# A change to a kernel

A Trainium2 kernel in raw Bass. Each change is traced through the code before it is run; then its result is given, and at the end why.

## The inputs

From the reference program:

~~~python
D_MODEL = 1024
BATCH = 1
SEQ = 512
DEPTH = 2
N_META = 16
GRID_W = 64
Q_BLOCK = 128
HEAD_DIM = 64
A_HEADS = D_MODEL // 256
A_VDIM = 2 * HEAD_DIM
B_HEADS = D_MODEL // 128
B_KV_HEADS = 2
C_HEADS = D_MODEL // 64
C_KV_HEADS = 2
WINDOW = 128
D_FF = 4 * D_MODEL
REL_BUCKETS = 32
REL_MAX_DIST = 128
REL_HEADS = A_HEADS + C_HEADS
ROPE_THETA = 10000.0
ROPE_AXIS_DIM = HEAD_DIM // 2
EPS = 1e-6
NEG_INF = -1e30
N_EVEN = (DEPTH + 1) // 2
N_ODD = DEPTH // 2
A_Q = A_HEADS * 2 * HEAD_DIM
A_K = A_HEADS * 2 * HEAD_DIM
A_V = A_HEADS * A_VDIM
B_Q = B_HEADS * HEAD_DIM
B_K = B_KV_HEADS * HEAD_DIM
B_V = B_KV_HEADS * HEAD_DIM
EVEN_SPLITS = (A_Q, A_Q + A_K, A_Q + A_K + A_V, A_Q + A_K + A_V + B_Q, A_Q + A_K + A_V + B_Q + B_K)
EVEN_IN = A_Q + A_K + A_V + B_Q + B_K + B_V
EVEN_MIX = A_HEADS * A_VDIM + B_HEADS * HEAD_DIM
C_Q = C_HEADS * HEAD_DIM
C_K = C_KV_HEADS * HEAD_DIM
ODD_SPLITS = (C_Q, C_Q + C_K)
ODD_IN = C_Q + 2 * C_K
ODD_MIX = C_HEADS * HEAD_DIM
def setup_inputs(seed=0):
    out = dict(first_inputs(seed))
    for name, value in second_inputs(seed + 1).items():
        if name != "x":
            out[name + "_2"] = value
    return out
def setup_inputs(seed=0):
    import zlib
    import numpy as np
    out = dict(_drawn_inputs(seed))
    spreads = {}
    factors = {'qk_norm': 8.0,
     'sinks': 8.0,
     'g_mix_2': 3.339,
     'a_re_2': 200.0,
     'a_im_2': 77.696,
     'log_dt_2': 95.704,
     'b_re_2': 148.32,
     'b_im_2': 155.528,
     'c_re_2': 154.752,
     'c_im_2': 137.104,
     'g_ffn_2': 3.1}
    for name, (base, spread) in spreads.items():
        noise = np.random.default_rng([zlib.crc32(name.encode()), seed]).standard_normal(out[name].shape)
        drawn = base * np.exp(spread * noise) if base else spread * noise
        out[name] = __import__('jax').numpy.asarray(drawn.astype(out[name].dtype))
    for name, factor in factors.items():
        out[name] = (out[name] * factor).astype(out[name].dtype)
    return out
~~~

## The kernel

This version passes the check below. Parts that the changes do not touch are left out, as marked.

~~~python
from contextlib import ExitStack, contextmanager
import math
import numpy as np
import concourse.bass as bass
from concourse import mybir
F32 = mybir.dt.float32
F32R = mybir.dt.float32r
I32 = mybir.dt.int32
ALU = mybir.AluOpType
ACT = mybir.ActivationFunctionType
AX_X = mybir.AxisListType.X
ds = bass.ds
P = 128
D_MODEL = 1024
SEQ = 512
N_META = 16
LEN = SEQ + N_META
# ... lines 18 to 40 left out
CHUNK = 8
# ... lines 42 to 50 left out
def shape_constants():
# ... lines 52 to 63 left out
    rows = np.concatenate([np.repeat(np.arange(8), 64), np.zeros(N_META)]).astype(np.float32)
# ... lines 65 to 80 left out
    def __init__(self, eng, sems, split=False):
        self.split = split
        self.eng, self.sems, self.n, self.i, self.per = eng, sems, {}, None, {}
    def at(self, name, back=0):
        v = self.n.get(name, 0) - back
        assert v > 0, name
        if self.i is None or not self.per.get(name, 0):
            return v
        v = self.i * self.per[name] + v
        if self.split:
            v = self.eng.to_reg(v)
            self.eng.wait_ge(self.sems[name], 1)
        return v
    def due(self, name, back=0):
        return self.n.get(name, 0) > back
    def up(self, name, by=1):
        self.saw(name, by)
        return by
# ... lines 99 to 102 left out
        before = dict(self.n)
# ... lines 104 to 123 left out
    def __init__(self, name, step, steps, body, peel=0, tail=0, order=None, **more):
        self.order = order
        self.name, self.step, self.steps, self.body, self.peel = name, step, steps, body, peel
# ... lines 127 to 136 left out
        at = self.peel * self.body
# ... lines 138 to 152 left out
def transposed_blocks_program(nc, a, out):
# ... lines 154 to 224 left out
    with ctx:
        def sb(stack, name, shape, dt=F32):
            return stack.enter_context(nc.sbuf_tensor(name, shape, dt))[tuple(slice(None) for _ in shape)]
# ... lines 228 to 275 left out
        with ExitStack() as s:
# ... lines 277 to 279 left out
            rows = sb(s, "rows", [P, P])
# ... lines 281 to 289 left out
        with ExitStack() as s:
            sb(s, "pad_s", [P, 34 * LEN])
            c_in = sb(s, "c_in", [P, 2, 4, 2, 64])
            pw_re = sb(s, "pw_re", [P, 16, CHUNK, 16])
            pw_im = sb(s, "pw_im", [P, 16, CHUNK, 16])
            tmp_s = sb(s, "tmp_s", [P, 2, 8, CHUNK, 16])
            pwt = sb(s, "pwt", [P, 2, 4 * P])
# ... lines 297 to 300 left out
            ct = sb(s, "ct", [P, 3, 16, 16])
            a_n = sb(s, "a_n", [P, 2, 16, CHUNK + 1])
            kern = sb(s, "kern", [P, 512])
# ... lines 304 to 343 left out
        def over(words, *tensors):
            with ExitStack() as s:
                sb(s, "pad_" + tensors[0][0], [P, words])
                return [sb(s, *t) for t in tensors]
        with ExitStack() as s:
            att_hi = sb(s, "att_hi", [P, 4, SEQ], F32R)
            att_lo = sb(s, "att_lo", [P, 4, SEQ], F32R)
        bb, = over(34 * LEN, ("bb", [P, 2, 16, 16]))
# ... lines 352 to 357 stand in the diff
        sincos, = over(AT_ROT, ("sincos", [32, 2, SEQ]))
        gtmp, = over(AT_ROT, ("gtmp", [P, 2, 2, SEQ]))
        y_hi, y_lo = over(AT_ENDS, ("y_hi", [P, 4, SEQ], F32R), ("y_lo", [P, 4, SEQ], F32R))
        y_t, = over(AT_SCAN, ("y_t", [P, 2, 2 * SEQ]))
        lse_t, = over(AT_SCAN, ("lse_t", [4, 8, SEQ]))
        share_lo, share_hi = over(AT_SCAN, ("share_lo", [4, 3, SEQ], F32R), ("share_hi", [4, 3, SEQ], F32R))
        sel_r, = over(AT_SCAN + 7 * SEQ, ("sel_r", [4, 4, P], F32R))
        y_in, = over(AT_U + 4 * SEQ, ("y_in", [P, 2, 2 * SEQ]))
        mix_ssm, = over(AT_U, ("mix_ssm", [P, DT, SEQ]))
# ... lines 367 to 377 left out
        both = ctx.enter_context(nc.psum_tensor("tps", [P, 2, 512], F32))[:, :, :]
        tps = [both[:, b, :] for b in range(2)]
        ops_ = [ctx.enter_context(nc.psum_tensor(f"ops{b}", [P, 512], F32))[:, :] for b in range(2)]
# ... lines 381 to 389 left out
        sems = {n: ctx.enter_context(nc.semaphore(n)) for n in (
            "raw0", "raw1", "raw2", "raw3",
            "hi", "lo",
            "unit_used",
            "full0", "full1",
            "stored0", "stored1",
# ... lines 396 to 441 left out
        class Pair:
            joint = False
            def turned_metas(self, bank):
                first, n = (1 if self.differ else 0), (1 if self.differ or self.joint else 2)
                at = (1 + first) * self.nq
                rows = 2 * N_META if self.joint else N_META
# ... lines 448 to 545 left out
        C_PAIRS, WINDOWS, at = [], [], 0
# ... lines 547 to 586 left out
        def result(T, kind=""):
            b = take(T, kind)
            T.saw(f"{kind}full{b}")
            return b
        def others(T, kind=""):
            b = take(T, kind)
            T.saw(f"{kind}full{b}")
            T.saw(f"{kind}stored{b}")
            return b
# ... lines 596 to 773 left out
        def _(pe):
            T = start(pe)
            mm = nc.tensor.matmul
            def open_(kind=""):
                b = take(T, kind)
                if T.due(f"{kind}stored{b}"):
                    pe.wait_ge(sems[f"{kind}stored{b}"], T.at(f"{kind}stored{b}"))
                return b
            def close(ins, b, kind=""):
                ins.then_inc(sems[f"{kind}full{b}"], T.up(f"{kind}full{b}"))
                T.saw(f"{kind}stored{b}")
# ... lines 785 to 794 left out
            def unit_in_parts(width):
                x_hi, x_lo = hn_hi, hn_lo
                spans = [(0, 0, 0, SEQ)] if width == SEQ else [(0, LEAD, 0, HALF), (1, 512, HALF, HALF)]
                banks, got = [], []
# ... lines 799 to 812 left out
            def unit_ahead(src, parts, wait_for):
# ... lines 814 to 816 left out
                def part_of(n):
                    if n == 0:
                        begun.part, begun.b = next_weights(), open_()
                    if n in wait_for:
                        b = (T.ring["o_"] - 2) % 2
                        pe.wait_ge(sems[f"o_stored{b}"], T.at(f"o_stored{b}"))
# ... lines 823 to 900 left out
            def transposes(kind, pairs):
                b = open_(kind)
                for out, x, k in pairs:
                    t = (tps if kind == "t_" else ops_)[b]
                    ins = nc.tensor.transpose(out(t), x, ident[k:k + x.shape[0], k:k + x.shape[0]])
                close(ins, b, kind)
            def attend(pairs, metaT, fill, drain):
# ... lines 908 to 933 left out
                def turn(s):
# ... lines 935 to 943 left out
                    if not p.wide:
# ... lines 945 to 947 left out
                        for x, to in zip(columns, half_places(p)):
                            for r in range(2):
                                rows = slice(64 * r, 64 * r + 64)
# ... lines 951 to 973 left out
                    b, last = p.b if p.wide else open_("o_"), len(p.tiles[0])
# ... lines 975 to 1030 left out
            def turn_next(k):
                if k + 3 < DT:
                    turn_x(k + 3)
                if k == 6:
                    T.saw("vec_in", 8 * 16)
                    pe.wait_ge(sems["vec_in"], T.at("vec_in"))
                    transposes("t_", [(lambda t: t[:, 0:67], rows[0:67, :], 0)])
            def token_stats(k):
# ... lines 1039 to 1042 left out
                b = open_("o_")
                for t in range(4):
                    ins = mm(ops_[b][:, t * P:(t + 1) * P], ones[:], diag[:, t, :], start=True, stop=True)
                close(ins, b, "o_")
                b = open_("o_")
                close(mm(ops_[b][:, 0:N_META], ones[0:N_META, :], diag_m[:], start=True, stop=True), b, "o_")
            for k in range(3):
                turn_x(k)
            def bias_products(at=(0, 512)):
# ... lines 1052 to 1054 left out
                for c in at:
                    n = min(512, N_REL - c)
                    b = open_("t_")
                    close(mm(tps[b][0:20, 0:n], table[:], onehot[:, c:c + n], start=True, stop=True), b, "t_")
# ... lines 1059 to 1061 left out
                    pe.wait_ge(sems["ssm_par"], T.at("ssm_par"))
                    T.saw("ssm_tab")
                    pe.wait_ge(sems["ssm_tab"], T.at("ssm_tab"))
                    transposes("t_", [(lambda t: t[:, 0:80], rows2[:], 0)])
                transposes("t_", [(lambda t, q=q: t[:, q * P:(q + 1) * P],
                                   c_in[:, part, q].rearrange("p a b -> p (a b)"), 0) for q in range(4)])
# ... lines 1068 to 1083 stand in the diff
                    transposes("t_", [(lambda t, q=q: t[:, q * P:(q + 1) * P],
                                       pw[:, 4 * n + q].rearrange("p a b -> p (a b)"), 0) for q in range(4)])
            H_LO = ("h_lo", DT)
            first_stats, second_stats = (lambda: stats(False)), (lambda: stats(True))
            def tokens_first(qkv, tiles):
                for v in tiles:
# ... lines 1090 to 1092 left out
            def head_sums(n):
                def sums():
                    T.saw("head_square")
                    pe.wait_ge(sems["head_square"], T.at("head_square"))
                    for _, x, w in spans1(sq[:, n % 2, :]):
                        b = open_("o_")
                        close(mm(ops_[b][:, 0:w], blockones[:], x, start=True, stop=True), b, "o_")
# ... lines 1100 to 1104 left out
            def value_tokens(qkv, v):
                b = T.ring[""] % 2
                pe.wait_ge(sems[f"stored{b}"], T.at(f"stored{b}"))
                tokens_first(qkv, (v,))
            project(even_in, None, H_LO, ahead=(turn_next, token_stats), after={
                1: bias_and_sums, 2: head_sums(1), 3: head_sums(2), 4: head_sums(3), 5: head_sums(4),
                **{6 + n: lambda v=v: value_tokens(qkv_e, v) for n, v in enumerate((17, 8, 9, 10, 11))}})
            T.saw("roped")
            early = [[(0, k) for k in (0, 1, 2)], [(0, k) for k in (4, 5, 6)], [(1, k) for k in (4, 5, 6)], [(0, 3)],
                     [(1, k) for k in (0, 1, 2)]]
            begun, drain = unit_ahead(MIX["even_out"], early, (3, 4))
            attend(A_PAIRS + B_PAIRS, metaT_e, unit_in_parts(LEN), drain)
            for kind in ("o_stored0", "o_stored1"):
                pe.wait_ge(sems[kind], T.at(kind))
# ... lines 1119 to 1125 stand in the diff
                project(by_name[f"down{i}1"], None, ("hidden_lo", MLP_HALF))
            mlp(0)
            project(odd_kv, None, H_LO, first_stats)
            project(odd_q, None, after={0: lambda: value_tokens(qkv_o, 9)})
            T.saw("kswap_in", 32)
            pe.wait_ge(sems["kswap_in"], T.at("kswap_in"))
# ... lines 1132 to 1137 left out
            def chunk_ends():
# ... lines 1139 to 1142 left out
                for ri, kind in ((0, "t_"), (1, "o_")):
                    for f in range(2):
                        b = open_(kind)
                        bank = (tps, ops_)[ri][b]
                        for g in range(16 * f, 16 * f + 16):
                            j, r0 = g // 2, 64 * (g % 2)
                            c = (j % 8) * N_CHUNK
                            ins = mm(bank[r0:r0 + 64, c:c + N_CHUNK], ends_w[:, ri, j, r0:r0 + 64],
                                     u_chunk[:, g, :], start=True, stop=True)
                        close(ins, b, kind)
            def ssm_outputs(half):
# ... lines 1154 to 1158 left out
                banks = open_("o_"), open_("o_")
                for w in range(4):
                    quads = [(odd, f, 16 * f + 8 * half + 2 * w + odd) for odd in range(2) for f in range(2)]
                    def out(odd, f):
                        return ops_[banks[odd]][64 * f:64 * f + 64, w * P:(w + 1) * P]
                    for odd, f, g in quads:
                        mm(out(odd, f).rearrange("p (j c) -> p j c", c=16), u_chunk[:, g, :], toe_in[:, :, g, :],
# ... lines 1166 to 1297 left out
            def turn_result(k):
                T.saw("result")
                pe.wait_ge(sems["result"], T.at("result"))
# ... lines 1301 to 1351 left out
        def _(act):
# ... lines 1353 to 1359 left out
            def next_hi(within):
# ... lines 1361 to 1372 left out
                fn(w_hi[:, n % 2], raw[:, n % 4], ACT.Copy).then_inc(sems["hi"], T.up("hi"))
# ... lines 1374 to 1419 left out
            def norm_tile(m, n, g0, second):
                v = real if second else (lambda t: t)
                fn(tile(hr_hi if second else hn_hi, m), v(tile(h, m)), ACT.Copy, scale=col(gains, m + g0)).then_inc(
# ... lines 1423 to 1427 left out
            def stats(second):
                for out in [real(rstd)] if second else [rstd[:, 0:HALF], rstd[:, HALF:LEN]]:
                    b = result(T, "o_")
                    act.wait_ge(sems[f"o_full{b}"], T.at(f"o_full{b}"))
                    fn(out, ops_[b][:, 0:out.shape[1]], ACT.Sqrt, bias=eps, scale=1.0 / D_MODEL).then_inc(
                        sems[f"o_stored{b}"], T.up(f"o_stored{b}"))
# ... lines 1434 to 1462 left out
            def attend(pairs, metaT):
                n, last_square, ring_0 = len(pairs), None, T.ring["o_"]
                stored_0, full_0 = (T.n.get(k, 0) for k in ("s_stored", "p_full"))
                def squares_of(s):
                    a, b = pairs[s], (ring_0 + s) % 2
                    act.wait_ge(sems[f"o_stored{b}"], T.at(f"o_stored{b}", 1))
# ... lines 1469 to 1477 left out
                def copies(s):
# ... lines 1479 to 1482 left out
                    if not p.wide:
                        at = half_places(p)[2 * k]
                        fn(metaT[0:N_META, s % 2].rearrange("p o (r q) -> p r o q", r=2),
                           both[0:N_META, :, at:at + 2 * 64].rearrange("p r (o q) -> p r o q", o=2), ACT.Copy).then_inc(
                            sems["metas"], T.up("metas"))
                        fn(probsT_f[:, s % 2, 0:2 * k, :].rearrange("p n (r q) -> p r n q", r=2),
                           both[:, :, 0:2 * k * 64].rearrange("p r (n q) -> p r n q", q=64), ACT.Copy).then_inc(
                            sems["p_stored"], T.up("p_stored"))
                        return
                    rows, which, meta = p.turned_metas(ops_[b])
                    fn(metaT[0:rows, s % 2, which, 0:p.nq], meta, ACT.Copy).then_inc(sems["metas"], T.up("metas"))
                    for a, x in p.carried(ops_[b]):
                        fn(a.mixed[0], a.part(x), ACT.Copy, scale=subln).then_inc(sems["metas"], T.up("metas"))
# ... lines 1496 to 1501 left out
                    fn(dst, src, ACT.Copy).then_inc(sems["p_stored"], T.up("p_stored"))
# ... lines 1503 to 1523 left out
            def tokens_first(vtok, places):
                for c in places:
                    b = result(T, "t_")
                    act.wait_ge(sems[f"t_full{b}"], T.at(f"t_full{b}"))
                    fn(vtok[:, 0:4, c:c + P], tps[b].rearrange("p (s q) -> p s q", q=P), ACT.Copy).then_inc(
                        sems[f"t_stored{b}"], T.up(f"t_stored{b}"))
                    b = result(T, "t_")
                    act.wait_ge(sems[f"t_full{b}"], T.at(f"t_full{b}"))
                    fn(vtok[0:N_META, 4, c:c + P], tps[b][0:N_META, 0:P], ACT.Copy).then_inc(
                        sems[f"t_stored{b}"], T.up(f"t_stored{b}"))
# ... lines 1534 to 1557 left out
            fn(w_hi[:, 0], raw[:, 0], ACT.Copy).then_inc(sems["hi"], T.up("hi"))
            b = others(T, "o_")
            act.wait_ge(sems[f"o_stored{b}"], T.at(f"o_stored{b}"))
            T.unit = 0
            for k in range(DT):
                b = others(T, "t_")
                act.wait_ge(sems[f"t_stored{b}"], T.at(f"t_stored{b}"))
                fn(hn_hi[:, k, :], h[:, k, :], ACT.Copy, scale=gains[:, k:k + 1]).then_inc(sems["h_hi"], T.up("h_hi"))
# ... lines 1566 to 1582 left out
            def token_stats():
                for out in (rstd[:, 0:SEQ], rstd[:, SEQ:LEN]):
                    b = result(T, "o_")
                    act.wait_ge(sems[f"o_full{b}"], T.at(f"o_full{b}"))
                    fn(out, ops_[b][:, 0:out.shape[1]], ACT.Copy).then_inc(sems[f"o_stored{b}"], T.up(f"o_stored{b}"))
                T.saw("rstd")
            def even_duty(m, s, t, b):
# ... lines 1590 to 1593 left out
                if 1 <= m <= 5:
# ... lines 1595 to 1598 left out
                    for c, w in ((0, HALF), (HALF, HALF)):
                        o = result(T, "o_")
                        act.wait_ge(sems[f"o_full{o}"], T.at(f"o_full{o}"))
                        fn(root_e[:, x % 2, c:c + w], ops_[o][:, 0:w], ACT.Sqrt, bias=eps,
                           scale=1.0 / 64).then_inc(sems[f"o_stored{o}"], T.up(f"o_stored{o}"))
# ... lines 1604 to 1635 left out
            def last_weights(banks):
                next_hi(False)
                T.unit += 1
                for _ in range(banks):
                    others(T, "t_")
# ... lines 1641 to 1645 left out
            def mlp(i, *more):
                for half in range(2):
                    def hidden(m, s, t, b):
# ... lines 1649 to 1652 left out
                        fn(tile((mid_hi, mr_hi)[i], m), x, ACT.Copy).then_inc(
                            sems["hidden_hi"], T.up("hidden_hi"))
                        if more and isinstance(m, int):
                            more[2 * half](m)
                    project(by_name[f"up{i}{half}"], hidden, first=None if half else (first_stats, second_stats)[i],
                            carry=True)
                    if half == 0:
# ... lines 1660 to 1666 stand in the diff
                            act.wait_ge(sems[f"ends_out{n % 2}"], T.at(f"ends_out{n % 2}"))
                        o = result(T, "t_")
                        act.wait_ge(sems[f"t_full{o}"], T.at(f"t_full{o}"))
                        fn(pwt[:, n % 2, :], tps[o][:], ACT.Copy).then_inc(
# ... lines 1671 to 1680 stand in the diff
                if m == 3:
                    for _ in range(3):
                        others(T, "t_")
                if m in (3, 5, 7, 9):
                    f, src, dst = ((ACT.Exp, 2, 3), (ACT.Exp, 4, 5), (ACT.Sin, 8, 9), (ACT.Sin, 10, 11))[m // 2 - 1]
# ... lines 1686 to 1688 left out
            def store_ca(m):
                if m == 0:
                    tables(8)
                if m == 13:
                    T.saw("ssm_tab", 3)
                    act.wait_ge(sems["ssm_tab"], T.at("ssm_tab"))
                    dma(ca_d[0], pw_re[:].rearrange("p a b c -> p (a b c)"), "ssm_out")
                    dma(ca_d[1], pw_im[:].rearrange("p a b c -> p (a b c)"), "ssm_out")
            mlp(0, parameters, tables, store_ca)
            act.wait_ge(sems["ssm_out"], T.at("ssm_out"))
            def pack_keys(m, s, t, b):
# ... lines 1700 to 1703 left out
                for at, k0, n in WINDOWS[2 * m:2 * m + 2]:
                    fn(keys_o[:, 0, at:at + LEAD_2], k_o[:, SEQ:SEQ + LEAD_2], ACT.Copy).then_inc(
                        sems["keys_packed"], T.up("keys_packed"))
                    fn(keys_o[:, 0, at + LEAD_2:at + LEAD_2 + n], k_o[:, k0:k0 + n], ACT.Copy).then_inc(
# ... lines 1708 to 1751 left out
            def copy_values(n):
                b = result(T, "t_")
                act.wait_ge(sems[f"t_full{b}"], T.at(f"t_full{b}"))
                fn(vtok_2[:, n % 2], tps[b].rearrange("p (s q) -> p s q", q=P), ACT.Copy).then_inc(
                    sems[f"t_stored{b}"], T.up(f"t_stored{b}"))
# ... lines 1757 to 1766 left out
            def copy_probs(n):
                prevs = group_keys(n)
                for x, b0 in ((0, 0), (1, 1))[0:2 if any(prevs) else 1]:
                    b = result(T, "t_")
                    act.wait_ge(sems[f"t_full{b}"], T.at(f"t_full{b}"))
                    fn(probsT_2[:, x, b0:4], tps[b][:, b0 * P:4 * P].rearrange("p (s q) -> p s q", q=P),
                       ACT.Copy).then_inc(sems[f"t_stored{b}"], T.up(f"t_stored{b}"))
            def keep_outputs(half):
                for odd in range(2):
                    b = result(T, "o_")
                    act.wait_ge(sems[f"o_full{b}"], T.at(f"o_full{b}"))
                    y = y_t[:, half, :].rearrange("p (j w e c) -> p w j e c", j=CHUNK, w=4, e=2)[:, :, :, odd, :]
                    fn(y, ops_[b].rearrange("p (w j c) -> p w j c", w=4, j=CHUNK), ACT.Copy).then_inc(
                        sems[f"o_stored{b}"], T.up(f"o_stored{b}"))
# ... lines 1781 to 1791 left out
            def round_y(half):
                for part in range(2):
                    b = result(T, "t_")
                    act.wait_ge(sems[f"t_full{b}"], T.at(f"t_full{b}"))
                    fn(by_token(y_hi, half, part), tps[b].rearrange("p (j f k) -> p j f k", j=4, f=2),
                       ACT.Copy).then_inc(sems["y_split"], T.up("y_split"))
                    T.saw("y_split")
                    T.saw(f"t_stored{b}")
            def weigh():
# ... lines 1801 to 1804 left out
                fn(sel_r[:], sel[:], ACT.Copy).then_inc(sems["sel_round"], T.up("sel_round"))
            def round_shares():
                act.wait_ge(sems["weights"], T.at("weights"))
                fn(share_hi[:], lse_t[:, 0:3, :], ACT.Copy).then_inc(sems["share_hi"], T.up("share_hi"))
            def round_attention(hd):
                T.saw("combined")
                act.wait_ge(sems["combined"], T.at("combined"))
                fn(att_hi[:, hd, :], o_2[:, 0, hd, :], ACT.Copy).then_inc(sems["mixed_hi"], T.up("mixed_hi"))
            def both_stats():
                for out, e in ((real(rstd), eps_sq), (real(sq[:, 0, :]), eps)):
                    b = result(T, "o_")
                    act.wait_ge(sems[f"o_full{b}"], T.at(f"o_full{b}"))
                    fn(out, ops_[b][:], ACT.Sqrt, bias=e, scale=1.0 / D_MODEL).then_inc(
                        sems[f"o_stored{b}"], T.up(f"o_stored{b}"))
                T.saw("rstd")
            def middle_tile(m, s, t, b):
# ... lines 1821 to 1895 left out
                if kind == "attn":
                    T.saw("gated")
                    act.wait_ge(sems["gated"], T.at("gated"))
                    fn(mixed_hi[:, n, :], G[:, 0, :], ACT.Copy).then_inc(sems["mixed_hi"], T.up("mixed_hi"))
            project(middle, middle_tile, own=[t for t, x in enumerate(MID) if x[0] == "glu_b"], first=both_stats)
            residual(out_2, 48, True)
            def ffn(m, s, t, b):
# ... lines 1903 to 1906 left out
                else:
                    T.saw("hidden_full", 2)
                    act.wait_ge(sems["hidden_full"], T.at("hidden_full"))
                    fn(tile(ffn_hi, m), G[:, 2, :], ACT.Copy).then_inc(sems["hidden_hi"], T.up("hidden_hi"))
            def round_p():
                for c in range(2):
                    b = result(T, "t_")
                    act.wait_ge(sems[f"t_full{b}"], T.at(f"t_full{b}"))
                    fn(p_hi[:, c, :], tps[b][:], ACT.Copy).then_inc(sems["p_split"], T.up("p_split"))
# ... lines 1916 to 1918 left out
            def down(m, s, t, b):
                stored(b)
                fn(tile(hr_hi, m), real(tile(h, m)), ACT.Copy).then_inc(sems["h_hi"], T.up("h_hi"))
            project(ffn_down, down)
            T.saw("sumsq")
            def keep_values():
                next_hi(False)
                T.unit += 1
                for n in range(2):
# ... lines 1928 to 1932 left out
                    fn(values_2[:, 2 * n:2 * n + 2, :], acc[b], ACT.Copy).then_inc(sems[f"stored{b}"], T.up(f"stored{b}"))
            def embed(k, b):
# ... lines 1935 to 1939 left out
                fn(out_t[:, k, :], real(h[:, k, :]), ACT.Copy, scale=gains[:, 56 + k:57 + k]).then_inc(
                    sems["result"], T.up("result"))
# ... lines 1942 to 1946 left out
            for n in range(2):
# ... lines 1948 to 1953 left out
                act.wait_ge(sems[f"o_full{o}"], T.at(f"o_full{o}"))
                fn(rstd_tok[:, 2 * n:2 * n + 2], ops_[o][:, 0:2], ACT.Sqrt, bias=eps, scale=1.0 / D_MODEL).then_inc(
                    sems[f"o_stored{o}"], T.up(f"o_stored{o}"))
# ... lines 1957 to 1959 left out
            fn(done, done, ACT.Copy, scale=rstd_tok[:, 2:3]).then_inc(sems["out_act"], T.up("out_act"))
# ... lines 1961 to 1967 left out
        def _(dve):
            T = start(dve)
            v = nc.vector
            def step(ins):
                ins.then_inc(sems["dve"], T.up("dve"))
                dve.wait_ge(sems["dve"], T.at("dve"))
# ... lines 1974 to 2000 left out
            def add_square(n, second):
# ... lines 2002 to 2005 left out
                v.tensor_tensor(r(sumsq), r(sumsq), r(sq[:, n % 2, :]), ALU.add).then_inc(
# ... lines 2007 to 2009 left out
            def stats(second):
                for _ in range(1 if second else 2):
                    b = others(T, "o_")
                    dve.wait_ge(sems[f"o_stored{b}"], T.at(f"o_stored{b}"))
# ... lines 2014 to 2034 left out
            def residual(pj, g0, second, twice=False):
# ... lines 2036 to 2039 left out
                def duty(m, s, t, b):
# ... lines 2041 to 2048 left out
                    if twice:
# ... lines 2050 to 2052 left out
                        v.tensor_tensor(sumsq2[:], sumsq2[:], sq2[:, s % 2, :], ALU.add).then_inc(
                            sems["sumsq2"], T.up("sumsq2"))
                project(pj, duty)
            def attend(pairs, last_unit):
# ... lines 2057 to 2069 left out
                def shares(s):
# ... lines 2071 to 2083 left out
                    v.scalar_tensor_tensor(S[1], S[1], st[:, 6:7], S[0], ALU.mult, ALU.add).then_inc(
                        sems["probs"], T.up("probs"))
                def outputs(s):
                    p = pairs[s]
                    b = result(T, "o_")
                    dve.wait_ge(sems[f"o_full{b}"], T.at(f"o_full{b}"))
                    if p.differ:
                        for rows, cols in p.blocks:
                            ins = v.tensor_copy(p.dest[rows], ops_[b][rows, cols])
                        ins.then_inc(sems[f"o_stored{b}"], T.up(f"o_stored{b}"))
                    else:
# ... lines 2095 to 2100 left out
                        v.tensor_tensor(lo, O, hi.bitcast(F32), ALU.subtract).then_inc(
                            sems[f"o_stored{b}"], T.up(f"o_stored{b}"))
                last_output = None
                for s in range(n + LAG + 1):
# ... lines 2105 to 2114 left out
                    if last_output and s == last_output + 2:
# ... lines 2116 to 2118 left out
                        v.tensor_tensor(dens[:, 3], dens[:, 3], dens[:, 2], ALU.add).then_inc(
# ... lines 2120 to 2132 left out
            dve.wait_ge(sems[f"o_full{b}"], T.at(f"o_full{b}"))
            v.tensor_copy(gains[:, 0:16], ops_[b][:, P:P + 16]).then_inc(sems["dve"], T.up("dve"))
            v.tensor_copy(h[:, :, SEQ:LEN], ops_[b][:, 0:P].rearrange("p (k m) -> p k m", m=N_META)).then_inc(
                sems[f"o_stored{b}"], T.up(f"o_stored{b}"))
            for k in range(DT + 2):
                if k < DT:
                    b = result(T, "t_")
                    dve.wait_ge(sems[f"t_full{b}"], T.at(f"t_full{b}"))
                    v.tensor_copy(real(h[:, k, :]), tps[b][:]).then_inc(sems[f"t_stored{b}"], T.up(f"t_stored{b}"))
# ... lines 2142 to 2150 left out
            dve.wait_ge(sems[f"t_full{b}"], T.at(f"t_full{b}"))
            v.tensor_copy(gains[:, 16:67], tps[b][:, 16:67]).then_inc(sems[f"t_stored{b}"], T.up(f"t_stored{b}"))
# ... lines 2153 to 2177 left out
            def bias_rows(at):
                for c in at:
                    n = min(512, N_REL - c)
                    b = result(T, "t_")
                    dve.wait_ge(sems[f"t_full{b}"], T.at(f"t_full{b}"))
                    v.tensor_scalar(bias_row[:, c:c + n], tps[b][0:20, 0:n], -1.0, None, ALU.mult).then_inc(
                        sems[f"t_stored{b}"], T.up(f"t_stored{b}"))
            def band_rows():
# ... lines 2186 to 2189 left out
                v.tensor_tensor(band_row[:], band_row[:], bias_row[:, REL - 255:REL + 257], ALU.add).then_inc(
# ... lines 2191 to 2230 left out
            def half_product(part, half, o, x, y, sign=1):
# ... lines 2232 to 2234 left out
                if part == 0:
# ... lines 2236 to 2239 left out
                    op = ALU.subtract if sign == 1 else ALU.add
                else:
# ... lines 2242 to 2245 left out
                    op = ALU.add if sign == 1 else ALU.subtract
                tt(o, t0, t1, op)
                yield
            def ssm_setup():
# ... lines 2250 to 2255 left out
                b = result(T, "t_")
                dve.wait_ge(sems[f"t_full{b}"], T.at(f"t_full{b}"))
                v.tensor_copy(par[:, 0:3, :], tps[b][:, 0:96].rearrange("p (a b) -> p a b", b=32)[:, :, 0:16]).then_inc(
                    sems[f"t_stored{b}"], T.up(f"t_stored{b}"))
                dve.wait_ge(sems[f"t_stored{b}"], T.at(f"t_stored{b}"))
                for ri in range(2):
                    b = result(T, "t_")
                    dve.wait_ge(sems[f"t_full{b}"], T.at(f"t_full{b}"))
                    src = tps[b].rearrange("p (t m r c) -> p t m r c", m=4, r=2, c=16)
                    for r in range(2):
                        for t in range(4):
                            kind = f"t_stored{b}" if (r, t) == (1, 3) else "dve"
                            v.tensor_copy(ct[64 * r:64 * r + 64, ri, 4 * t:4 * t + 4, :],
                                          src[64 * r:64 * r + 64, t, :, r, :]).then_inc(sems[kind], T.up(kind))
                    if ri == 0:
                        ask(v.memset(p(23), 0.0))
                        yield
# ... lines 2273 to 2278 stand in the diff
                tt(p(6), p(1), p(3), ALU.mult)
                yield
                yield
                answer()
                for _ in reduce_angle(p(6), p(7), p(8), p(10), p(9), ask):
# ... lines 2284 to 2294 left out
                step(v.tensor_scalar(p(14), a_re, -1.0, None, ALU.add))
                tt(p(15), p(0), p(0), ALU.mult)
                tt(p(16), p(1), p(1), ALU.mult)
                tt(p(15), p(15), p(16), ALU.add)
# ... lines 2299 to 2301 left out
                tt(p(16), p(16), p(17), ALU.add)
# ... lines 2303 to 2323 left out
                pw, ops = (pw_re, pw_im), 0
                for part in range(2):
                    for half in range(2):
                        for _ in half_product(part, half, pw, (mid(bb[:, 0]), mid(bb[:, 1])),
                                              (bc(re[:, :, 7::-1], 16), bc(im[:, :, 7::-1], 16))):
                            ops += 1
                            if ops in (3, 6, 9):
                                yield
                v.memset(p(23), 0.0).then_inc(sems["ssm_tab"], T.up("ssm_tab"))
                yield
                skip = sq[:, 0, 0:512]
# ... lines 2335 to 2348 stand in the diff
                for kind in ("t_full0", "t_full1"):
                    dve.wait_ge(sems[kind], T.at(kind))
                ops = 0
                for part in range(2):
                    for half in range(2):
                        for _ in half_product(part, half, pw, (mid(ct[:, 0]), mid(ct[:, 2])),
# ... lines 2355 to 2373 left out
            for _ in range(2):
                b = others(T, "o_")
                dve.wait_ge(sems[f"o_stored{b}"], T.at(f"o_stored{b}"))
# ... lines 2377 to 2380 left out
            def even_tile(m, s, t, b):
# ... lines 2382 to 2400 left out
                if 1 <= m <= 5:
                    x = m - 1
                    for _ in range(2):
                        o = others(T, "o_")
                        dve.wait_ge(sems[f"o_stored{o}"], T.at(f"o_stored{o}"))
# ... lines 2406 to 2450 left out
            def last_keys():
                T.saw("hi")
                T.saw("lo")
                for _ in range(2):
                    b = result(T, "t_")
                    dve.wait_ge(sems[f"t_full{b}"], T.at(f"t_full{b}"))
# ... lines 2457 to 2460 left out
                for b, at, n, c in ((0, LEAD, HALF, 0), (1, 512, HALF - N_META, HALF)):
                    v.tensor_tensor(k[:, N_META + c:N_META + c + n], flat_t[:, at:at + n], rstd[:, c:c + n],
                                    ALU.mult).then_inc(sems[f"t_stored{b}"], T.up(f"t_stored{b}"))
            def last_queries():
# ... lines 2465 to 2467 left out
                dve.wait_ge(sems[f"t_full{b}"], T.at(f"t_full{b}"))
                v.scalar_tensor_tensor(real(qkv_o[:, DT - 1, :]), tps[b], -SCALE_64, real(rstd), ALU.mult,
                                       ALU.mult).then_inc(sems[f"t_stored{b}"], T.up(f"t_stored{b}"))
# ... lines 2471 to 2516 left out
            dve.wait_ge(sems[f"o_stored{b}"], T.at(f"o_stored{b}"))
# ... lines 2518 to 2520 left out
            root_h = sems[f"o_stored{root_h}"], T.at(f"o_stored{root_h}")
# ... lines 2522 to 2540 left out
            def scan():
# ... lines 2542 to 2566 left out
                for ri in range(2):
                    now = S[:, ri, :, 1:, 0:n]
                    v.tensor_tensor(x0, carry[0], power[ri], ALU.mult).then_inc(sems["dve"], T.up("dve"))
# ... lines 2570 to 2618 left out
            def group_tops(n):
# ... lines 2620 to 2626 left out
                for half in range(2):
                    T.saw(f"s_full{half}")
                    dve.wait_ge(sems[f"s_full{half}"], T.at(f"s_full{half}"))
                    for b in (2 * half, 2 * half + 1):
# ... lines 2631 to 2633 left out
                        v.tensor_tensor_reduce(probs_2[:, b, 0:w], acc[half][:, 1, c:c + w], mask, 1.0, -3e38,
                                               ALU.add, ALU.max, lse[:, 0, g, hd, b:b + 1]).then_inc(
# ... lines 2636 to 2639 left out
            def group_outputs(n):
                g, hd = GROUPS_HEADS[n]
                o = result(T, "o_")
                dve.wait_ge(sems[f"o_full{o}"], T.at(f"o_full{o}"))
                v.tensor_copy(reorder(o_2[:, g, hd, :], g), reordered_rows(ops_[o], g)).then_inc(
                    sems[f"o_stored{o}"], T.up(f"o_stored{o}"))
# ... lines 2646 to 2650 left out
            def keep_ends():
                v.memset(state[:, :, :, 0:1], 0.0).then_inc(sems["dve"], T.up("dve"))
                for ri, kind in ((0, "t_"), (1, "o_")):
                    for f in range(2):
                        b = result(T, kind)
                        dve.wait_ge(sems[f"{kind}full{b}"], T.at(f"{kind}full{b}"))
                        v.tensor_copy(state[:, ri, 8 * f:8 * f + 8, 1:],
                                      (tps, ops_)[ri][b].rearrange("p (j k) -> p j k", j=8)).then_inc(
# ... lines 2659 to 2679 left out
            def rest_of_y(half):
                for part in range(2):
# ... lines 2682 to 2684 left out
                    dve.wait_ge(sems[f"t_full{b}"], T.at(f"t_full{b}"))
                    v.tensor_tensor(by_token(y_lo, half, part), tps[b].rearrange("p (j f k) -> p j f k", j=4, f=2),
                                    by_token(y_hi, half, part).bitcast(F32), ALU.subtract).then_inc(
                        sems[f"t_stored{b}"], T.up(f"t_stored{b}"))
            L = [lse_t[:, n, :] for n in range(8)]
            def keep_rows(part):
                for kind, g in (((0, 0), (0, 1)), ((0, 2), (1, 0)), ((1, 1), (1, 2)))[part]:
                    b = result(T, "t_")
                    dve.wait_ge(sems[f"t_full{b}"], T.at(f"t_full{b}"))
                    v.tensor_copy(reorder(L[3 * kind + g], g), reordered_rows(tps[b][0:4, :], g)).then_inc(
                        sems[f"t_stored{b}"], T.up(f"t_stored{b}"))
# ... lines 2696 to 2719 left out
            def combine(part):
                for n in (2 * part, 2 * part + 1):
                    hd, g = n // 3, n % 3
                    b = result(T, "o_")
                    dve.wait_ge(sems[f"o_full{b}"], T.at(f"o_full{b}"))
                    o = o_2[:, g, hd, :]
                    v.tensor_tensor(o, o, ops_[b][:], ALU.mult).then_inc(sems[f"o_stored{b}"], T.up(f"o_stored{b}"))
                    dve.wait_ge(sems[f"o_stored{b}"], T.at(f"o_stored{b}"))
# ... lines 2728 to 2739 left out
            def middle_tile(m, s, t, b):
# ... lines 2741 to 2825 left out
                if kind == "attn":
                    dve.wait_ge(sems["dve"], T.at("dve"))
                    dve.wait_ge(sems[f"stored{b}"], T.at(f"stored{b}"))
                    v.tensor_tensor(G[:, 0, :], G[:, 0, :], mix_ssm[:, n, :], ALU.add).then_inc(
# ... lines 2830 to 2855 left out
            for c in range(2):
                b = result(T, "t_")
                dve.wait_ge(sems[f"t_full{b}"], T.at(f"t_full{b}"))
                T.saw("p_split")
                dve.wait_ge(sems["p_split"], T.at("p_split"))
                v.tensor_tensor(p_lo[:, c, :], tps[b][:], p_hi[:, c, :].bitcast(F32), ALU.subtract).then_inc(
                    sems[f"t_stored{b}"], T.up(f"t_stored{b}"))
# ... lines 2863 to 2872 left out
            def keep_result(k):
                b = result(T, "t_")
                dve.wait_ge(sems[f"t_full{b}"], T.at(f"t_full{b}"))
                v.tensor_copy(out_sb[:, :, k * P:(k + 1) * P], tps[b].rearrange("p (q c) -> p q c", q=4)).then_inc(
                    sems[f"t_stored{b}"], T.up(f"t_stored{b}"))
# ... lines 2878 to 2885 left out
            def embed(k, b):
# ... lines 2887 to 2891 left out
                v.tensor_tensor(hm, hm, G, ALU.add).then_inc(sems["gated"], T.up("gated"))
# ... lines 2893 to 2897 left out
            for n in range(2):
# ... lines 2899 to 2911 left out
                dve.wait_ge(sems[f"o_stored{o}"], T.at(f"o_stored{o}"))
# ... lines 2913 to 2915 left out
                dve.wait_ge(sems[f"t_full{b}"], T.at(f"t_full{b}"))
                if n == 0:
                    dve.wait_ge(sems[f"t_stored{kept}"], T.at(f"t_stored{kept}"))
# ... lines 2919 to 2939 left out
~~~

## The check

Each version is built for the chip and then run in the instruction-level simulator with its race detector on. The run must end, and the outputs must be finite and agree with the reference within bounds. A version can fail by a data race, a semaphore race, a deadlock, NaN or inf, wrong values, a read of memory that it has not written, or a refusal by the build. The simulator fills memory that was never written with NaN and refuses most reads of bytes that still belong to an earlier tile.

## Change 1, to the kernel above

~~~diff
--- before.py
+++ after.py
@@ -352,6 +352,7 @@
         AT_O, AT_ROT, AT_ENDS, AT_SCAN, AT_U = (n * SEQ for n in (8, 24, 32, 40, 48))
         AT_U += 32
         ang, pos_i = over(AT_O, ("ang", [32, 3, SEQ]), ("pos_i", [32, SEQ], I32))
+        ct_bd, = over(34 * LEN, ("ct_bd", [P, 2, 16, 32]))
         toe_in, = over(AT_O + 4 * SEQ, ("toe_in", [P, CHUNK, 32, 16]))
         ca_re, ca_im = over(AT_ENDS, ("ca_re", [P, 16, P]), ("ca_im", [P, 16, P]))
         mixed_hi, mixed_lo = over(AT_O, ("mixed_hi", [P, DT, SEQ], F32R), ("mixed_lo", [P, DT, SEQ], F32R))
@@ -1068,16 +1069,19 @@
             def kernel_products():
                 T.saw("ssm_tab")
                 pe.wait_ge(sems["ssm_tab"], T.at("ssm_tab"))
-                banks = open_("o_"), open_("o_")
-                for g in range(32):
-                    j, r0 = g // 2, 64 * (g % 2)
-                    out = ops_[banks[g % 2]][:, 16 * j:16 * j + 16]
-                    mm(out, pw_re[r0:r0 + 64, j].rearrange("p a b -> p (a b)"), ct[r0:r0 + 64, 0, j, :],
-                       start=True, stop=False)
-                    ins = mm(out, pw_im[r0:r0 + 64, j].rearrange("p a b -> p (a b)"), ct[r0:r0 + 64, 2, j, :],
-                             start=False, stop=True)
-                    if g >= 30:
-                        close(ins, banks[g % 2], "o_")
+                b = open_("o_")
+                for r in range(4):
+                    for ri, pw in enumerate((pw_re, pw_im)):
+                        for x in range(4):
+                            j = 4 * r + x
+                            ins = mm(ops_[b][32 * x:32 * x + 32, r * P:(r + 1) * P], ct_bd[:, ri, j, :],
+                                     pw[:, j].rearrange("p a b -> p (a b)"), start=ri == 0, stop=ri == 1)
+                close(ins, b, "o_")
+            def turn_kernel():
+                b = (T.ring["o_"] - 1) % 2
+                pe.wait_ge(sems[f"o_stored{b}"], T.at(f"o_stored{b}"))
+                transposes("t_", [(lambda t, r=r: t[:, r * P:(r + 1) * P], pwt[:, 1, r * P:(r + 1) * P], 0)
+                                  for r in range(4)])
             def turn_powers(part):
                 pw = (pw_re, pw_im)[part // 2]
                 for n in range(part % 2 * 2, part % 2 * 2 + 2):
@@ -1119,7 +1123,8 @@
             project(even_out, MIX["even_out"], begun=begun)
             def mlp(i):
                 turns = {2: lambda: turn_parameters(0), 3: lambda: turn_parameters(1)}
-                tables = {4: kernel_products, **{5 + n: lambda n=n: turn_powers(n) for n in range(3)}}
+                tables = {4: kernel_products, 5: lambda: (turn_kernel(), turn_powers(0)),
+                          6: lambda: turn_powers(1), 7: lambda: turn_powers(2)}
                 project(by_name[f"up{i}0"], None, H_LO, (first_stats, second_stats)[i], {} if i else turns)
                 project(by_name[f"down{i}0"], None, ("hidden_lo", MLP_HALF), None, {} if i else tables)
                 project(by_name[f"up{i}1"], None, None, None, {} if i else {0: lambda: turn_powers(3)})
@@ -1660,7 +1665,16 @@
                         project(by_name[f"down{i}{half}"], (lambda m, s, t, b: more[1](m)) if more else None)
                     else:
                         residual(by_name[f"down{i}{half}"], (8, 40)[i], i == 1, twice=i == 1)
+            kernel_table = []
             def tables(m):
+                if m == 4:
+                    o = result(T, "o_")
+                    act.wait_ge(sems[f"o_full{o}"], T.at(f"o_full{o}"))
+                    fn(pwt[:, 1, :], ops_[o][:], ACT.Copy).then_inc(
+                        sems[f"o_stored{o}"], T.up(f"o_stored{o}"))
+                if m == 5:
+                    o = others(T, "t_")
+                    kernel_table.append((sems[f"t_stored{o}"], T.at(f"t_stored{o}")))
                 if m >= 5:
                     for n in (2 * (m - 5), 2 * (m - 5) + 1):
                         if n >= 2:
@@ -1671,10 +1685,8 @@
                             sems[f"t_stored{o}"], T.up(f"t_stored{o}"))
                         act.wait_ge(sems[f"t_stored{o}"], T.at(f"t_stored{o}"))
                         dma(ends_d[n // 4, :, n % 4 * 512:(n % 4 + 1) * 512], pwt[:, n % 2, :], f"ends_out{n % 2}")
-                if m == 5:
-                    for _ in range(2):
-                        o = others(T, "o_")
-                        act.wait_ge(sems[f"o_stored{o}"], T.at(f"o_stored{o}"))
+                if m == 6:
+                    act.wait_ge(*kernel_table[0])
                     dma(kern_d[0:P], kern[:], "ssm_out")
                     dma(kern_d[P:2 * P], zero_s[:], "ssm_out")
             def parameters(m):
@@ -2273,6 +2285,11 @@
                 dve.wait_ge(sems["t_stored0"], T.at("t_stored0"))
                 dve.wait_ge(sems["t_stored1"], T.at("t_stored1"))
                 step(v.tensor_scalar(ct[:, 2], ct[:, 1], -1.0, None, ALU.mult))
+                step(v.memset(ct_bd[:], 0.0))
+                for ri in range(2):
+                    for r in range(2):
+                        rows = slice(64 * r, 64 * r + 64)
+                        step(v.tensor_copy(ct_bd[rows, ri, :, 16 * r:16 * r + 16], ct[rows, 2 * ri]))
                 yield
                 answer()
                 ask(v.tensor_tensor(p(4), p(0), p(3), ALU.mult))
@@ -2335,14 +2352,13 @@
                 step(v.memset(skip, 0.0))
                 step(v.tensor_tensor(skip[96:128].rearrange("p (g c) -> p g c", c=16),
                                      bcm(ident[96:128, 112:128], 32), bc(d_chunk[96:128, :], 16), ALU.mult))
-                for f in range(2):
-                    o = result(T, "o_")
-                    dve.wait_ge(sems[f"o_full{o}"], T.at(f"o_full{o}"))
-                    v.tensor_tensor(kern[:].rearrange("p (j f c) -> p f j c", f=2, c=16)[:, f],
-                                    ops_[o][:, 0:256].rearrange("p (j c) -> p j c", c=16),
-                                    skip.rearrange("p (j f c) -> p f j c", f=2, c=16)[:, f], ALU.add).then_inc(
-                        sems[f"o_stored{o}"], T.up(f"o_stored{o}"))
-                for _ in range(5):
+                yield
+                others(T, "o_")
+                o = result(T, "t_")
+                dve.wait_ge(sems[f"t_full{o}"], T.at(f"t_full{o}"))
+                v.tensor_tensor(kern[:], tps[o], skip, ALU.add).then_inc(
+                    sems[f"t_stored{o}"], T.up(f"t_stored{o}"))
+                for _ in range(4):
                     yield
                 for _ in range(8):
                     others(T, "t_")
~~~

### Trace

**Step 1. The hunks in order.**
1. A new overlay `ct_bd` of shape [P, 2, 16, 32] is placed at `34 * LEN`.
2. `kernel_products` now takes one `o_` bank instead of two and multiplies `ct_bd` by `pw_re`/`pw_im`. A new `turn_kernel` transposes `pwt[:, 1]` into one `t_` bank.
3. The PE schedule in `mlp` runs `turn_kernel` ahead of `turn_powers(0)` after tile 5.
4. ACT `tables`: at m == 4 it copies the `o_` bank into `pwt[:, 1, :]`; at m == 5 it skips one `t_` bank and keeps its `t_stored` target; at m == 6 it waits on that target and stores `kern`.
5. DVE, after `ct[:, 2]`: a memset of `ct_bd` and four copies from `ct`.
6. DVE: the sum into `kern` moves one yield later, reads a `t_` bank, and one trailing yield goes away.

**Step 2. Where does `ct_bd` lie?** `over(words, ...)` enters a pad of `words` words and then the tensors, and leaves the stack. Two calls with the same first argument and no lasting allocation between them start at the same address. The neighbours are `bb, = over(34 * LEN, ("bb", [P, 2, 16, 16]))`, then the `AT_*` constants, `ang, pos_i = over(AT_O, ...)`, then `ct_bd, = over(34 * LEN, ...)`. None of these leaves anything allocated. So `bb` takes words 34\*528 = 17952 to 18463 (2\*16\*16 = 512), and `ct_bd` takes 17952 to 18975 (2\*16\*32 = 1024). `ct_bd[:, 0]` is 16\*32 = 512 words: exactly the whole of `bb`. The block `pad_s` of `34 * LEN` followed by `c_in` (2\*4\*2\*64 = 1024 words) has the same offset, so `c_in` is probably the same range too; lasting allocations in lines 304 to 343 are left out. Three questions follow: is `c_in` dead, is `bb` dead, and does `ct_bd` survive to its read?

**Step 3. `c_in`.** PE reads it in `turn_parameters`, two parts, each closed with `t_full`. DVE's loop `for ri in range(2)` waits `t_full{b}` for each part before copying into `ct`, and only afterwards comes `step(v.memset(ct_bd[:], 0.0))`. The PE reads are over before the first write. That overlap is harmless.

**Step 4. `bb` against `ct_bd`.** The printed order in `ssm_setup` on DVE is:
- (a) `step(v.memset(ct_bd[:], 0.0))` and four copies `ct_bd[rows, ri, :, 16 * r:16 * r + 16]`;
- (b) the parameter arithmetic `p(4)`, `p(6)`, `p(14)` to `p(17)`;
- (c) `half_product(part, half, pw, (mid(bb[:, 0]), mid(bb[:, 1])), ...)` for parts 0 and 1, halves 0 and 1, which reads `bb`;
- (d) `v.memset(p(23), 0.0).then_inc(sems["ssm_tab"], ...)`.

PE then does (e): `pe.wait_ge(sems["ssm_tab"], ...)` and `mm(..., ct_bd[:, ri, j, :], ...)`.

The lines that write `bb` are left out. Their place does not matter to the finding. Were `bb` written before (a), the memset and copies would destroy it, and (c) would build `pw_re` and `pw_im` out of `ct` blocks and zeros. Were it written between (a) and (c), it would replace all of `ct_bd[:, 0]`, which no printed line writes again before (e). Both readings need the same 512 words per partition to hold different tensors, with one write of `ct_bd` ahead of both.

By numbers for j = 0: `ct_bd[:, 0, 0, :]` is words 17952 to 17983. As `bb`, these are `bb[:, 0, 0, :]` and `bb[:, 0, 1, :]`. The matmul at r = 0, ri = 0, x = 0 would therefore take 32 columns of B data in place of a block diagonal of C. A middle one, j = 8, reads words 18208 to 18239, which is `bb[:, 1, 0:2, :]`. The last, j = 15, reads 18432 to 18463, the end of `bb`. All sixteen real products are affected; the imaginary half, words 18464 on, lies past `bb`.

**Step 5. What kind of failure is it?** The bytes are written and finite, so no NaN follows. In the second case PE's read comes after `ssm_tab`, which DVE raises after having consumed `bb`, so the read is ordered. A `bb` written by another engine could instead be unordered with the memset; its writer is not printed. The input factors raise `b_re_2` and `c_re_2` by about 150. `kern` feeds `kern_d` and through it the Toeplitz products, so the state-space branch could depart from the reference.

**Step 6. The remaining places: the new matmuls.** K is 128, M is 32, N is 128; outputs start at partitions 0, 32, 64, 96, which are legal column tiles. In quadrant x, `start=True` at (r, ri = 0) is followed by `start=False` at (r, ri = 1) in the same quadrant and columns, with no other start in that quadrant between. The Trainium skill's PSUM page says the flag clears one bank on the quadrants written, so earlier r columns keep their data and only lose bits. The accumulation is sound. `close` sits on the last matmul, and matmuls complete in program order.

**Step 7. The layout.** The transpose sends row 32x + 16h + c of column block r to column 128r + 32x + 16h + c = 32j + 16h + c, with j = 4r + x. That equals 16g + c for g = 2j + h, the order of `skip`. `ct_bd` takes `ct[:, 0]` and `ct[:, 2]`, the operands used before. This closes.

**Step 8. `pwt[:, 1]`.** ACT writes it at m = 4 and raises `o_stored`; `turn_kernel` waits on that. ACT rewrites it at m = 5 for n = 1, after `t_full` from the second transposes of `turn_powers(0)`, issued on PE behind `turn_kernel`. PE's order makes the earlier reads complete.

**Step 9. Rings and progress.** PE takes one `o_` and one `t_`; ACT takes `result(T, "o_")` and `others(T, "t_")`; DVE takes `others(T, "o_")` and `result(T, "t_")`. The three counts agree. `turn_powers(0)` on its second bank needs DVE's `t_stored`, so DVE must reach its new segment without tile 6. The yields that place it are partly left out; total yields stay equal (1 + 4 against 5). No hang is shown. The vector add reads one PSUM tensor and one SBUF tensor, which is legal. At m == 6 the kept wait covers `kern` before its store.

**Step 10. Weighing.** The overlay clash of steps 2 and 4 holds on every schedule, since both orders lose one tensor. A hang through the moved yield, and a race through an unseen writer of `bb`, remain possible only. The forecast is a run that ends with finite outputs away from the reference: wrong values.

Verdict before the run: it gives wrong values (chance of passing: 5 in 100).

### Result

The version read memory that it had not written, or went out of bounds.

~~~text
RuntimeError: Attempt to read data for sbuf tensor ct_bd (id: 118) accessed memory that's potentially conflicting with
  - bb (line 227, 
~~~

## Trying a fix

Steps 2 and 4 found it: the refused read of `ct_bd` names `bb`, which shares its first 512 words at `34 * LEN`; the message is cut after "line 227". The block diagonal needs 1024 other words; `pwt` holds exactly those, and ACT's printed writes follow the products.

~~~diff
--- before.py
+++ after.py
@@ -353,5 +353,5 @@
         AT_U += 32
         ang, pos_i = over(AT_O, ("ang", [32, 3, SEQ]), ("pos_i", [32, SEQ], I32))
-        ct_bd, = over(34 * LEN, ("ct_bd", [P, 2, 16, 32]))
+        ct_bd = pwt.rearrange("p t (j c) -> p t j c", c=32)
         toe_in, = over(AT_O + 4 * SEQ, ("toe_in", [P, CHUNK, 32, 16]))
         ca_re, ca_im = over(AT_ENDS, ("ca_re", [P, 16, P]), ("ca_im", [P, 16, P]))
~~~

As a view of `pwt`, `ct_bd` no longer shares words with `bb`. ACT first overwrites `pwt[:, 1]` after `o_full` of the products, and `pwt[:, 0]` later still, so all matmul reads are over. No space is added. The risk is an earlier tenant of those words in left-out lines, or a hang or shifted ring from the moved yield that the refusal hid. A pass is more likely than not. Chance of passing: 68 in 100.

The patched version passed the check.

The run confirms that giving `ct_bd` the words of `pwt` removes the refused read, and neither the earlier tenant nor the hang or shifted ring feared in the forecast showed; the patched version was not run on a chip. The patch cures the fault: it adds no wait and keeps the whole change. Its price is an order: `ct_bd` must be read before ACT's copy at m == 4, which `o_full` ensures. No other printed place needs mending.

## Why change 1 failed

The deciding rule is in the check section: the simulator refuses most reads of bytes that still belong to an earlier tile. The refused read is likely the matmul of `kernel_products`, the only printed reader of `ct_bd`. Before the change the products took their operand straight from `ct`, so they did not read the words of `bb`.

On a chip too, though not run, one tensor's values would replace the other's, so `kern` would be built from wrong numbers.

The trace in hindsight. Steps 2 and 4 found the real pair with correct counts; the outcome went wrong in step 5. It rightly set NaN aside, but from there it went to wrong values, assuming without checking that the run would continue to the comparison. The refusal named in the check section precedes any comparison.

Step 4's "Their place does not matter to the finding" holds for the clash, but the place decides which read is refused: `bb` written first would point to `half_product` reading `bb`; written later, to the matmul reading `ct_bd`. The message fits the later write, whose line is left out. Step 2 also compared only tensors at the same offset: by the same reckoning `ca_re` and `ca_im` at `AT_ENDS` take words 16384 to 20479, which cover all of `ct_bd`, and the trace did not weigh them. Step 10 repeated the error by ranking wrong values first.

The two possible faults it left open differ. The moved yield stands in the patched version, which ended its run. The race with an unseen writer of `bb` goes with the overlap, which the patched version does not have.

To carry over. When a change overlays a new SBUF tensor by word offset, compare its range with that of every tensor that shares any of its words, whatever offset that tensor starts at, and order the writes and reads of both. If one is written on shared words between the other's last write of them and a read of them, expect this simulator to refuse that read, as it does most such reads, before any values are compared.
